# A change to a kernel

A Trainium2 kernel in raw Bass. Each change is traced through the code before it is run; then its result is given, and at the end why.

## The inputs

From the reference program:

~~~python
D_MODEL = 1024
BATCH = 1
SEQ = 256
DEPTH = 2
F32 = jnp.float32
N_EVEN = (DEPTH + 1) // 2
N_ODD = DEPTH // 2
EPS = 1e-6
ROPE_THETA = 500000.0
HG_DIM = 128
HG_WIDTH = D_MODEL // 2
HG_HEADS = HG_WIDTH // HG_DIM
HG_CHUNK = 64
NSA_HD = 64
NSA_WIDTH = D_MODEL // 2
NSA_HEADS = NSA_WIDTH // NSA_HD
NSA_KV = 2
CMP_LEN = 32
CMP_STRIDE = 16
CMP_HIDDEN = 256
SEL_LEN = 64
SEL_TOPN = 8
NSA_WINDOW = 512
NSA_QBLOCK = 64
FORCE_BONUS = 1e4
SWA_HD = 64
SWA_HEADS = D_MODEL // SWA_HD
SWA_KV = 2
SWA_WINDOW = 128
SWA_QBLOCK = 128
N_GROUPS = 4
EXP_PER_GROUP = 8
N_EXPERTS = N_GROUPS * EXP_PER_GROUP
TOP_K = 2
EXPERT_FF = 512
MOE_BLOCK = 256
EV_PROJ = 4 * HG_WIDTH + NSA_WIDTH + 6 * NSA_KV * NSA_HD + 3 * NSA_HEADS
OD_PROJ = SWA_HEADS * SWA_HD + 2 * SWA_KV * SWA_HD
kernel_name = 'hybrid_hgrn2_nsa_swa_hmoe'
~~~

The reference program's inputs, by name, type and shape:

~~~text
x: float32 [1, 256, 1024]
ev_norm: float32 [1, 1024]
ev_w_in: float32 [1, 1024, 3352]
hg_lb_logits: float32 [2, 512]
hg_out_gain: float32 [1, 128]
nsa_q_gain: float32 [1, 64]
nsa_k_gain: float32 [1, 3, 64]
nsa_cmp_pe: float32 [1, 2, 32, 64]
nsa_cmp_w1: float32 [1, 2, 2048, 256]
nsa_cmp_w2: float32 [1, 2, 256, 64]
ev_w_out: float32 [1, 1024, 1024]
od_norm: float32 [1, 1024]
od_w_in: float32 [1, 1024, 1280]
swa_q_gain: float32 [1, 64]
swa_k_gain: float32 [1, 64]
swa_sinks: float32 [1, 16]
od_w_out: float32 [1, 1024, 1024]
moe_norm: float32 [2, 1024]
moe_w_grp: float32 [2, 1024, 4]
moe_b_grp: float32 [2, 4]
moe_w_exp: float32 [2, 1024, 32]
moe_b_exp: float32 [2, 32]
moe_w_gate: float32 [2, 32, 1024, 512]
moe_w_up: float32 [2, 32, 1024, 512]
moe_w_down: float32 [2, 32, 512, 1024]
~~~

## The kernel

This version passes the check below. Parts that the changes do not touch are left out, as marked.

~~~python
from contextlib import ExitStack
import numpy as np
import concourse.bass as bass
from concourse import mybir
P = 128
S = 256
TT = S // P
D = 1024
KD = D // P
EPS = 1e-6
HG_H, HG_D = 4, 128
HGW = HG_H * HG_D
HD = 64
# ... lines 14 to 16 left out
SW_H, SW_G = 16, 2
N_EXP, N_GRP, FF = 32, 4, 512
NR = N_GRP + N_EXP
CAP = 32
QE = 4
# ... lines 22 to 27 left out
QC = 3 * QE
# ... lines 29 to 39 left out
NEG = -1.0e30
# ... lines 41 to 48 left out
def columns(parts):
    at, out = 0, {}
    for name, n in parts:
        out[name] = (at, at + n)
        at += n
    return out, at
SMALL, SMALL_N = columns([
    ("g0", KD), ("g1", KD), ("g2", KD), ("g3", KD), ("lb", 2 * HG_H), ("hgg", HG_D),
    ("qg", HD), ("kcg", HD), ("ksg", HD), ("kwg", HD), ("sqg", HD), ("skg", HD),
    ("pe", 2 * CMP_LEN // 2), ("sink", SW_H), ("rb0", NR), ("rb1", NR),
    ("rw0", KD * NR), ("rw1", KD * NR), ("w2", 2 * 2 * HD)])
SMALL_FIRST = SMALL["lb"][1]
TABLE, TABLE_N = columns([
    ("id", P), ("ones", P), ("tri", P), ("lvl", (LEVELS - 2) * P), ("causal", 2 * P), ("window", 2 * P),
# ... lines 63 to 69 stand in the diff
        def sb(name, shape, dt=F):
            return ctx.enter_context(nc.sbuf_tensor(name, shape, dt))
        def sem(name):
            return ctx.enter_context(nc.semaphore(name))
        ring = sb("ring", [P, NRING, CW])
        SM = sb("SM", [P, SMALL_N])
        TB = sb("TB", [P, TABLE_N])
        x = sb("x", [P, TT, D])
        xn = sb("xn", [P, TT, D])
        probT = sb("probT", [P, 2, 1024])
# ... lines 80 to 87 left out
        hT = side[2][:, 0:2048].rearrange("p (k t) -> p k t", k=KD)
        prob = side[2][:, 2048:4096].rearrange("p (b c) -> p b c", b=2)
        at = 0
# ... lines 91 to 105 left out
        rank = sb("rank", [P, TT, N_EXP])
# ... lines 107 to 109 left out
        PS = ctx.enter_context(nc.psum_tensor("PS", [P, 8, 512], F))
# ... lines 111 to 129 left out
        squares = xn[:, 1, 512:1024]
        qT_free = qT[:, NH // 2:, :].rearrange("p a t -> p (a t)")
        vbd = qT_free[:, 0:512].rearrange("p (g h d) -> p g h d", g=2, h=4)
        pcT = qT_free[:, 512:1024].rearrange("p (g a t) -> p g a t", g=2, a=TT)
        flat = heads[:, :, :, :].rearrange("p a h d -> p (a h d)")
        kcd = flat[0:16, 768:1024].rearrange("p (g r d) -> p g r d", g=2, r=2)
# ... lines 136 to 141 stand in the diff
        silu, hid, hidT = scr6[:, 0, :, :], scr6[:, 1, :, :], scr6[:, 2, :, :]
        pick, pickw = scr6[:, 3, :, :], scr6[:, 4, :, :]
        pickT = scr[:, 5 * S:6 * S]
        def buffer(n):
            return ring[:, n, :] if n < NRING else side[n - NRING][:, :]
        def sm(name, parts=P):
            return SM[0:parts, SMALL[name][0]:SMALL[name][1]]
        def tb(name, parts=P):
            return TB[0:parts, TABLE[name][0]:TABLE[name][1]]
        ident = tb("id")
        ST, _ = columns([("ssq", 2), ("var", 2), ("rs", 2), ("nt", 8), ("eps", 1), ("lbm", 4), ("lbe", 8),
                         ("lbs", 4), ("lb", 4),
# ... lines 154 to 160 stand in the diff
        ident_loaded, small_loaded = sem("ident_loaded"), sem("small_loaded")
        xT_loaded = [sem(f"xT_loaded{half}") for half in range(2)]
        gained_dve, gained_act = sem("gained_dve"), sem("gained_act")
# ... lines 164 to 166 left out
        first_landed = [sem(f"first_landed{h}") for h in range(HG_H - 1)] + [w_landed[0]]
        chunk_done = sem("chunk_done")
        zeroed = sem("zeroed")
# ... lines 170 to 175 stand in the diff
        gate_parts_ready, gates_done = sem("gate_parts_ready"), sem("gates_done")
        raw_done, heads_projected = sem("raw_done"), sem("heads_projected")
        hv_done, hgate_done = sem("hv_done"), sem("hgate_done")
# ... lines 179 to 192 left out
        scored, masked, shifted, exped = sem("scored"), sem("masked"), sem("shifted"), sem("exped")
        prob_turned, probT_ready, pv_done, o_done = (sem("prob_turned"), sem("probT_ready"), sem("pv_done"),
                                                     sem("o_done"))
        hg_o, hg_sq, hg_ssq, hg_rs, cat_ready = (sem("hg_o"), sem("hg_sq"), sem("hg_ssq"), sem("hg_rs"),
                                                 sem("cat_ready"))
        cat_turned, catT_ready, out_done = sem("cat_turned"), sem("catT_ready"), sem("out_done")
        routed, grp_shift, grp_exp, e2_shift, e2_exp = (sem("routed"), sem("grp_shift"), sem("grp_exp"),
                                                        sem("e2_shift"), sem("e2_exp"))
        chosen, ranked, route_ready = sem("chosen"), sem("ranked"), sem("route_ready")
        m_pick, m_pickw_turned, m_pickT = sem("m_pick"), sem("m_pickw_turned"), sem("m_pickT")
# ... lines 203 to 211 left out
        U1 = len(even_units)
# ... lines 213 to 231 left out
        def _(sp):
# ... lines 233 to 248 left out
            def quads(base, first, layer):
                done, slots = DONE_MOE[layer], MOE_SLOT[layer]
                at = 0 if first is None else first
                def row(j, i):
                    return weights[bass.ds(base + j + QC * (i % QUADS), 1)].rearrange("a p n -> p (a n)")
                def again(j, i):
                    sp.wait_ge(chunk_done, done - QC + QC * i + (QC if j == 5 else j + 1))
                    load(slots[j], row(j, i))
                def last_of(i):
                    sp.wait_ge(chunk_done, done + 6 - QC + QC * i)
# ... lines 259 to 262 left out
                for j in range(EARLY):
                    again(j, at + 1)
                last_of(at + 1)
                for j in range(EARLY, QC - 1):
                    again(j, at + 1)
                with sp.Fori(at + 2, end) as i:
                    last_of(i)
                    for j in range(QC - 1):
# ... lines 271 to 273 left out
            for c in range(1, EV_CHUNKS):
                if c == 2:
                    sp.dma_start(TB[:, 2 * P:TABLE_N], table[:, 2 * P:TABLE_N]).then_inc(tables_loaded, 16)
                    sp.dma_start(SM[:, SMALL_FIRST:SMALL_N], small[:, SMALL_FIRST:SMALL_N]).then_inc(tables_loaded, 16)
                if c >= NRING:
# ... lines 279 to 285 stand in the diff
                    sp.wait_ge(ssq_ready, 2 * TT)
                load(MOE_SLOT[0][j], weights[MOE0 + j])
            end0 = quads(MOE0, None, 0)
            for k in range(OD_CHUNKS):
                sp.wait_ge(chunk_done, DONE_ODD - QC + QC * end0 + k + 1)
                load(ODD_SLOT[k], weights[ODD0 + k])
# ... lines 292 to 298 stand in the diff
                    sp.wait_ge(ssq_ready, 4 * TT)
                load(MOE_SLOT[1][j], weights[MOE1 + j])
            end1 = quads(MOE1, end0, 1)
# ... lines 302 to 306 left out
        def _(pool):
            pool.memset(s("eps"), EPS).then_inc(zeroed, 1)
# ... lines 309 to 329 left out
            for lv in range(1, LEVELS - 1):
# ... lines 331 to 335 left out
                pool.tensor_tensor(r[:, :, 0, :], r[:, :, 0, :], a[:, :, 1, m - 1:m].broadcast_to([P, nb, m]),
                                   ALU.add).then_inc(pool_step, 1)
                n += 1
                pool.wait_ge(pool_step, n)
                pool.tensor_tensor(a[:, :, 1, :], a[:, :, 1, :], a[:, :, 0, m - 1:m].broadcast_to([P, nb, m]),
                                   ALU.add).then_inc(sums_ready, 1)
# ... lines 342 to 348 left out
            pool.wait_ge(hT_turned, 2 * TT + 1)
# ... lines 350 to 355 left out
        def _(pe):
            def landed(c):
                pe.wait_ge(w_landed[even_slot(c)], 16 * (c // NRING + 1))
                return buffer(even_slot(c))
            def odd_landed(k, iters):
                slot = ODD_SLOT[k]
                pe.wait_ge(w_landed[slot], 16 * (loads_before(slot, 0) + 1) + 16 * iters)
                return buffer(slot)
# ... lines 364 to 369 left out
                return buffer(slot)
            def turn_tokens(u, t, half, iters=None):
# ... lines 372 to 378 stand in the diff
                tr.then_inc(hT_turned, 1)
            def hT_complete(u, t, half):
                pe.wait_ge(hT_halves[half], TT * u + t + 1)
            def project(w, bank, t, n, ks=range(KD)):
                for k in ks:
                    mm = pe.matmul(PS[:, bank, 0:n], hT[:, k, t * P:(t + 1) * P], w[:, k, 0:n],
                                   start=(k == 0), stop=(k == KD - 1))
                return mm
            def project_T(w, bank0):
                for h in range(HG_H):
                    for k in range(KD):
                        if h == 0 and k % 4 == 0:
                            hT_complete(0, 1, k // 4)
                        mm = pe.matmul(PS[:, bank0 + h // 2, (h % 2) * S:(h % 2 + 1) * S],
                                       w[:, k, h * P:(h + 1) * P], hT[:, k, :],
                                       start=(k == 0), stop=(k == KD - 1))
                return mm
            def cols(w):
                return w.rearrange("p (k n) -> p k n", k=KD)
# ... lines 398 to 417 left out
            def scores(u):
                if u >= 1:
                    pe.wait_ge(masked, u)
                _, _, t, h0, n = units[u]
# ... lines 422 to 426 left out
                mm.then_inc(scored, 1)
# ... lines 428 to 435 left out
            def values(u):
                _, _, t, h0, n = units[u]
# ... lines 438 to 455 left out
            def turn_keys(layer):
                ks, kb = (4, 2) if layer == 0 else (2, 0)
# ... lines 458 to 468 left out
            def turn_cat(layer, t):
                pe.wait_ge(cat_ready, TT * layer + t + 1)
                b = 0 if t else 6
                for k in range(KD):
                    tr = pe.transpose(PS[:, b + k // 4, (k % 4) * P:(k % 4 + 1) * P],
                                      cat[:, t, k * P:(k + 1) * P], ident)
                tr.then_inc(cat_turned, 1)
            def out_projection(layer, t, half, c, iters, ks=range(KD)):
                w = cols(landed(c + half) if layer == 0 else odd_landed(c + half, iters))
                if half == 0:
                    pe.wait_ge(catT_ready, 2 * (TT * layer + t + 1))
                mm = project(w, (4 if t else 6) + half, t, 512, ks)
                if KD - 1 in ks:
                    mm.then_inc(chunk_done if t else out_done, 1)
            def heads_of(w, q, n):
                return project(w, groups[q][4], groups[q][0], n)
            def project_first():
                w = ring[:, 0, :].rearrange("p (h k n) -> p h k n", h=HG_H, k=KD)
                for h in range(HG_H):
# ... lines 488 to 496 left out
                    if h == 2:
                        pe.wait_ge(ident_loaded, 16)
                        pe.wait_ge(rs_spread, TT)
                        for t in range(TT):
                            tr = pe.matmul(PS[:, 0, t * P:(t + 1) * P], tb("ones"), rs_diag[:, t, :],
# ... lines 502 to 534 left out
            heads_of(w, 3, 512).then_inc(chunk_done, 1)
# ... lines 536 to 540 left out
            for l in range(half):
                for kv in range(2):
# ... lines 543 to 547 left out
                    if l == half - 1:
                        mm.then_inc(chunk_done, 1)
# ... lines 550 to 574 left out
            project(w_values, 4, 1, 512).then_inc(chunk_done, 1)
# ... lines 576 to 596 left out
            project(w, 7, 1, 512).then_inc(chunk_done, 1)
# ... lines 598 to 634 left out
            out_projection(0, 0, 0, 9, None)
            turn_probs(5)
            values(4)
            values(5)
# ... lines 639 to 669 stand in the diff
                    for k in range(4):
                        for t in range(TT):
                            d = 4 * half + k
                            mm = pe.matmul(PS[:, half, k * P:(k + 1) * P], xn[:, t, d * P:(d + 1) * P],
                                           pick[:, t, :], start=(t == 0), stop=(t == TT - 1))
                    mm.then_inc(m_gathered, 1)
                    if half == 0:
                        pe.wait_ge(m_pick, i + 1 + layer)
                        for t in range(TT):
                            tr = pe.transpose(PS[:, 2, t * P:(t + 1) * P], pickw[:, t, :], ident)
                        tr.then_inc(m_pickw_turned, 1)
                pe.wait_ge(m_pickT, i + 1)
                for e in range(QE):
                    b = 2 + e % 2
                    tok = slice(e * CAP, (e + 1) * CAP)
                    for up in range(2):
# ... lines 686 to 693 left out
                        mm.then_inc(chunk_done, 1)
                    pe.wait_ge(m_hid, QE * i + e + 1)
                    pe.transpose(PS[:, b, 2 * P:3 * P], hid[:, e % 2, :], ident).then_inc(m_hid_turned, 1)
                    w = moe_landed(layer, i, 3 * e + 2).rearrange("p (f n) -> p f n", f=4)
                    pe.wait_ge(m_hidT, QE * i + e + 1)
# ... lines 699 to 703 left out
                    mm.then_inc(chunk_done, 1)
                pe.wait_ge(m_y, 2 * QE * i + 2 * QE)
# ... lines 706 to 720 left out
            end0 = experts(0, 0)
# ... lines 722 to 729 left out
            heads_of(w, G1 + 1, 256).then_inc(chunk_done, 1)
# ... lines 731 to 737 left out
            heads_of(wq0, G1 + 4, 512).then_inc(chunk_done, 1)
# ... lines 739 to 743 left out
            heads_of(wq1, G1 + 5, 512).then_inc(chunk_done, 1)
# ... lines 745 to 774 left out
        def _(act):
            steps = [0]
            def link(ins):
                steps[0] += 1
                ins.then_inc(act_step, 1)
                act.wait_ge(act_step, steps[0])
            def banks(b, n):
                return PS[:, b:b + n, :].rearrange("p b c -> p (b c)")
            def rsqrt(dst, src, done, scale=1.0, bias=0.0):
                link(act.activation(dst, src, ACT.Ln, bias=bias, scale=scale))
                act.activation(dst, dst, ACT.Exp, scale=-0.5).then_inc(done, 1)
            def norm(u, t, iters=None):
                if u == 0:
                    act.wait_ge(x_loaded[t], 16)
                    if t == 0:
                        act.wait_ge(zeroed, 1)
# ... lines 791 to 797 stand in the diff
                rsqrt(s("rs")[:, t:t + 1], s("ssq")[:, t:t + 1], rs_ready, 1.0 / D, s("eps"))
            def evacuate_hT(u, t):
                half = 1 - u % 2
# ... lines 801 to 807 stand in the diff
                act.wait_ge(xT_loaded[half], 16)
                for k in range(4 * half + 2, 4 * half + 4):
                    ins = act.activation(xg[:, k, :], xT[:, k, :], ACT.Copy, scale=sm("g0")[:, k:k + 1])
# ... lines 811 to 815 left out
            act.dma_start(TB[:, 0:2 * P], table[:, 0:2 * P]).then_inc(ident_loaded, 16)
# ... lines 817 to 819 left out
            norm(0, 0)
            norm(0, 1)
            act.wait_ge(rs_turned, 1)
            act.activation(rsT, PS[:, 0, 0:S], ACT.Copy).then_inc(rsT_ready, 1)
# ... lines 824 to 826 left out
            act.activation(hkf, probT[:, 0, :], ACT.Sigmoid, scale=-1.0).then_inc(keep_ready, 1)
# ... lines 828 to 830 left out
            for h in range(HG_H):
                ins = act.activation(lsum[:, h, :], lsum[:, h, :], ACT.Ln, bias=s("lb")[:, h:h + 1],
                                     scale=s("omlb")[:, h:h + 1])
            link(ins)
            act.activation(s("rcp")[:, 0:1], s("eps"), ACT.Copy).then_inc(logf_ready, 1)
            act.preload_act_table_set(LN_EXP)
            act.wait_ge(chunk_done, 2)
            act.activation(hq[:, :, :].rearrange("p h t -> p (h t)"), banks(6, 2), ACT.Copy).then_inc(hq_ready, 1)
# ... lines 839 to 850 left out
            def take_heads(q, bank_done, count):
                t, lo, hi, _, b = groups[q]
                act.wait_ge(bank_done, count)
                n = (hi - lo) * HD
                scale = 1.0
                if q >= G1:
                    act.wait_ge(rs_refined, t + 1)
                    scale = s("rs")[:, t:t + 1]
                act.activation(heads[:, t, lo:hi, :], PS[:, b, 0:n].rearrange("p (k d) -> p k d", k=hi - lo), ACT.Copy,
                               scale=scale)
# ... lines 861 to 863 left out
                act.activation(squares[:, 0:n], PS[:, b, 0:n], ACT.Square, scale=scale).then_inc(head_sq, 1)
# ... lines 865 to 869 left out
            def evacuate_queries(n, q, bank):
                act.wait_ge(q_turned, n)
                t, lo = groups[q][0:2]
                act.activation(qT[:, lo // 2:lo // 2 + 4, t * P:(t + 1) * P],
                               PS[:, bank, :].rearrange("p (a t) -> p a t", a=4), ACT.Copy).then_inc(q_read, 1)
            def evacuate_keys(layer):
                ks, kb = (4, 2) if layer == 0 else (2, 0)
                act.wait_ge(k_turned, layer + 1)
                act.activation(kT_hi[64:P, 0:ks, :].rearrange("p a t -> p (a t)"),
                               PS[64:P, kb:kb + ks // 2, :].rearrange("p b c -> p (b c)"),
                               ACT.Copy).then_inc(kT_act, 1)
# ... lines 881 to 891 left out
            def evacuate_probs(u):
                act.wait_ge(prob_turned, u + 1)
                act.activation(probT[:, u % 2, :], banks(2, 2), ACT.Copy).then_inc(probT_ready, 1)
            def evacuate_cat(layer, t):
                act.wait_ge(cat_turned, TT * layer + t + 1)
                act.activation(hT[:, 4:8, t * P:(t + 1) * P],
                               PS[:, 1 if t else 7, :].rearrange("p (k t) -> p k t", k=4),
                               ACT.Copy).then_inc(catT_ready, 1)
# ... lines 900 to 907 left out
            act.wait_ge(chunk_done, 4)
            act.activation(hidden_parts, PS[:, 5, 0:S], ACT.Copy).then_inc(gate_parts_ready, 1)
            decays(4)
            act.wait_ge(gates_done, 1)
            act.activation(gate[:, :, :, :].rearrange("p a h b -> p a (h b)"),
                           PS[:, 5, S:S + 64].rearrange("p (a n) -> p a n", a=TT)[:, :, 0:24],
                           ACT.Exp, scale=-1.0).then_inc(gates_read, 1)
# ... lines 915 to 921 left out
            act.wait_ge(chunk_done, 7)
            act.activation(hidden_parts, PS[:, 5, 0:CMP_HID], ACT.Copy).then_inc(cmp_parts, 1)
# ... lines 924 to 935 left out
            act.activation(hv[:, 0, :], PS[:, 4, :], ACT.Copy).then_inc(hv_ready, 1)
# ... lines 937 to 942 left out
            act.wait_ge(chunk_done, 8)
            act.activation(hv[:, 1, :], PS[:, 4, :], ACT.Copy).then_inc(hv_ready, 1)
# ... lines 945 to 947 left out
            act.activation(pcf, pcf, ACT.Exp, scale=HD ** -0.5).then_inc(cmp_exp, 1)
# ... lines 949 to 952 left out
            act.wait_ge(chunk_done, 9)
# ... lines 954 to 957 left out
            act.activation(pcT[:, :, :, :].rearrange("p g a t -> p (g a t)"), PS[:, 5, :],
                           ACT.Copy).then_inc(pcT_ready, 1)
# ... lines 960 to 963 left out
            act.activation(osq, banks(6, 2), ACT.Square).then_inc(hg_sq, 1)
            evacuate_probs(2)
            act.wait_ge(hg_ssq, 1)
            rsqrt(s("gr"), s("gs"), hg_rs)
            exps(4)
            evacuate_probs(3)
            evacuate_cat(0, 0)
            exps(5)
# ... lines 972 to 982 stand in the diff
                act.activation(s("e2"), s("e2"), ACT.Exp).then_inc(e2_exp, 1)
            def products_done(layer, i, j):
                act.wait_ge(chunk_done, DONE_MOE[layer] + j + 1 + QC * i)
            def quad(layer, i):
                act.wait_ge(m_pickw_turned, i + 1)
                act.activation(pickT[:, :], PS[:, 2, 0:S], ACT.Copy).then_inc(m_pickT, 1)
                for e in range(QE):
# ... lines 990 to 992 left out
                    for q in range(2):
                        ins = act.activation(yq[e * CAP:(e + 1) * CAP, q * 256:(q + 1) * 256],
                                             PS[q * CAP:(q + 1) * CAP, 4 + e % 2, 0:256], ACT.Copy)
# ... lines 996 to 1006 left out
            end0 = experts(0, 0)
# ... lines 1008 to 1046 left out
        def _(dve):
            steps = [0]
            def link(ins):
                steps[0] += 1
                ins.then_inc(dve_step, 1)
                dve.wait_ge(dve_step, steps[0])
            def tt(o, a, b, op):
                return dve.tensor_tensor(o, a, b, op)
            def last(ap, n):
                return ap.unsqueeze(len(ap.shape)).broadcast_to(list(ap.shape) + [n])
# ... lines 1057 to 1060 left out
            def mean(v, n, done):
                dve.tensor_scalar(v, v, 1.0 / n, EPS, ALU.mult, ALU.add).then_inc(done, 1)
# ... lines 1063 to 1066 left out
            def norm(u, t):
                dve.wait_ge(ssq_ready, TT * u + t + 1)
                link(dve.tensor_scalar(s("var")[:, t:t + 1], s("ssq")[:, t:t + 1], 1.0 / D, EPS, ALU.mult, ALU.add))
                dve.wait_ge(rs_ready, TT * u + t + 1)
                refine(s("rs")[:, t:t + 1], s("var")[:, t:t + 1], s("nt")[:, t:t + 1])
                if u == 0:
                    dve.tensor_scalar(rs_diag[:, t, :], ident, s("rs")[:, t:t + 1], None,
                                      ALU.mult).then_inc(rs_spread, 1)
                elif u == 2:
                    dve.tensor_copy(s("var")[:, t:t + 1], s("rs")[:, t:t + 1]).then_inc(rs_refined, 1)
                else:
                    dve.tensor_scalar(xn[:, t, :], x[:, t, :], s("rs")[:, t:t + 1], None,
                                      ALU.mult).then_inc(xn_ready, 1)
            def evacuate_hT(u, t):
                half = u % 2
                dve.wait_ge(hT_turned, 2 * TT * (u - 1) + 2 * t + half + 1)
                g = sm("g%d" % u)[:, 4 * half:4 * half + 4]
                tt(hT[:, 4 * half:4 * half + 4, t * P:(t + 1) * P],
                   PS[:, 2 * t + half, :].rearrange("p (k t) -> p k t", k=4), last(g, P),
                   ALU.mult).then_inc(hT_halves[half], 1)
            dve.wait_ge(small_loaded, 16)
            for half in range(2):
                dve.wait_ge(xT_loaded[half], 16)
                ks = slice(4 * half, 4 * half + 2)
# ... lines 1091 to 1098 left out
            for half in range(2):
                ks = slice(4 * half, 4 * half + 4)
# ... lines 1101 to 1154 left out
            def normalise_heads(q):
                t, lo, hi, gains, _ = groups[q]
# ... lines 1157 to 1165 left out
                tmp = [rots[:, j * 64:j * 64 + n * 8].rearrange("p (h c) -> p h c", h=n) for j in range(4)]
# ... lines 1167 to 1173 left out
            def evacuate_keys(layer):
                ks, kb = (4, 2) if layer == 0 else (2, 0)
# ... lines 1176 to 1224 left out
            tmp = [rots[0:16, j * 16:(j + 1) * 16].rearrange("p (h c) -> p h c", h=2) for j in range(4)]
# ... lines 1226 to 1237 left out
            def front(u):
                layer, _, t, h0, n = units[u]
                w = width(u)
                b = u % 2
                dve.wait_ge(scored, u + 1)
# ... lines 1243 to 1247 left out
                tt(pr, banks(0, 2).rearrange("p (h c) -> p h c", h=n), mid(mask, n), ALU.add).then_inc(masked, 1)
# ... lines 1249 to 1256 left out
            def finish(u):
# ... lines 1258 to 1264 left out
                if layer == 1:
# ... lines 1266 to 1268 left out
                    dst = cat[:, t, h0 * HD:(h0 + n) * HD].rearrange("p (b h c) -> p b h c", b=nb, h=4)
                    tt(dst, o[:, :, :, 0:HD], last(rc2, HD), ALU.mult).then_inc(o_done, 1)
                else:
                    link(dve.reciprocal(rc2, o[:, :, :, HD]))
                    link(tt(rc, rc, gate[:, t, h0:h0 + n, br + 1], ALU.mult))
                    tt(weighted[:, 0:nb, :, :], o[:, :, :, 0:HD], last(rc2, HD), ALU.mult).then_inc(o_done, 1)
                    dve.wait_ge(o_done, u + 1)
                    dst = cat[:, t, HGW + h0 * HD:HGW + (h0 + n) * HD]
# ... lines 1277 to 1286 left out
            tt(pch, pch, last(s("cm"), 16), ALU.subtract).then_inc(cmp_shift, 1)
# ... lines 1288 to 1316 left out
            link(dve.tensor_reduce(s("gs"), osq.rearrange("p (h d) -> p h d", d=HG_D), AX.X, ALU.add))
# ... lines 1318 to 1320 left out
            refine(s("gr"), s("gs"), s("nt"))
            link(tt(og.rearrange("p (h d) -> p h d", d=HG_D), banks(6, 2).rearrange("p (h d) -> p h d", d=HG_D),
                    last(s("gr"), HG_D), ALU.mult))
            dve.wait_ge(hgate_gained, 2)
            tt(cat[:, :, 0:HGW], og.rearrange("p (a n) -> p a n", a=TT), hgate, ALU.mult).then_inc(cat_ready, 1)
            finish(2)
            front(5)
            def evacuate_cat(layer, t):
# ... lines 1329 to 1404 stand in the diff
                dve.wait_ge(e2_exp, layer + 1)
                link(dve.tensor_scalar(s("w1"), s("e2"), 1.0, None, ALU.add))
                link(dve.reciprocal(s("w1"), s("w1")))
                link(tt(s("w2"), s("e2"), s("w1"), ALU.mult))
                tt(s("w1"), s("w1"), s("gsum"), ALU.mult)
                link(tt(s("w2"), s("w2"), s("gsum"), ALU.mult))
# ... lines 1411 to 1423 stand in the diff
                lf = loop_f[:, layer:layer + 1]
                link(dve.tensor_scalar(lf, s("np"), float(QUADS), float(QUADS), ALU.mult, ALU.add))
                if layer == 1:
                    link(tt(lf, lf, loop_f[:, 0:1], ALU.add))
                dve.tensor_copy(loop_end[0:1, layer:layer + 1], lf[0:1, :]).then_inc(route_ready, 1)
            def quad(layer, i):
                g = sm("g%d" % (2 * layer + 1))
                for half in range(2):
                    dve.wait_ge(m_gathered, 2 * i + half + 1)
                    tt(gatherT[:, 4 * half:4 * half + 4, :], PS[:, half, :].rearrange("p (k c) -> p k c", k=4),
                       last(g[:, 4 * half:4 * half + 4], P), ALU.mult).then_inc(m_gatherT, 1)
                pick_quad((i + 1) % QUADS, i + 2 + layer)
                for e in range(QE):
                    b = 2 + e % 2
                    dve.wait_ge(m_silu, QE * i + e + 1)
                    tt(hid[:, e % 2, :], silu[:, e % 2, :], PS[:, b, P:2 * P], ALU.mult).then_inc(m_hid, 1)
                    dve.wait_ge(m_hid_turned, QE * i + e + 1)
                    dve.tensor_copy(hidT[:, e % 2, :], PS[:, b, 2 * P:3 * P]).then_inc(m_hidT, 1)
                    dve.wait_ge(chunk_done, DONE_MOE[layer] + 3 * e + 3 + QC * i)
# ... lines 1443 to 1446 left out
                for n in range(4):
                    dve.wait_ge(m_comb, 4 * i + n + 1)
                    xs = x[:, n // 2, (n % 2) * 512:(n % 2 + 1) * 512]
                    tt(xs, xs, PS[:, 6 + n % 2, :], ALU.add).then_inc(m_acc[n // 2], 1)
# ... lines 1451 to 1459 left out
            end0 = experts(0, 0)
# ... lines 1461 to 1481 left out
            dve.memset(s("rcp"), 0.0).then_inc(cat_ready, 1)
# ... lines 1483 to 1490 left out
            dve.memset(s("rcp"), 0.0).then_inc(cat_ready, 1)
# ... lines 1492 to 1535 left out
def kernel(**inputs):
# ... lines 1537 to 1541 left out
    hgq, hgf, hgi, hgg, nq, kc, vc, ks, vs, kw, vw, gt = [w[:, cut[n]:cut[n + 1]] for n in range(12)]
# ... lines 1543 to 1557 left out
    for layer, base in ((0, MOE0), (1, MOE1)):
# ... lines 1559 to 1563 left out
    odd = np.concatenate([chunked(sw[:, SW_H * HD:]), chunked(sw[:, :SW_H * HD]), chunked(a["od_w_out"][0])])
# ... lines 1565 to 1567 left out
    sm = {"g0": col(a["ev_norm"][0]), "g1": col(a["moe_norm"][0]), "g2": col(a["od_norm"][0]),
# ... lines 1569 to 1576 left out
    for layer in range(2):
        sm["rb%d" % layer] = rows(np.concatenate([a["moe_b_grp"][layer], a["moe_b_exp"][layer]]))
        rw = np.concatenate([a["moe_w_grp"][layer], a["moe_w_exp"][layer]], 1)
# ... lines 1580 to 1591 left out
~~~

## The check

Each version is built for the chip and then run in the instruction-level simulator with its race detector on. The run must end, and the outputs must be finite and agree with the reference within bounds. A version can fail by a data race, a semaphore race, a deadlock, NaN or inf, wrong values, a read of memory that it has not written, or a refusal by the build. The simulator fills memory that was never written with NaN and refuses most reads of bytes that still belong to an earlier tile. The race detector takes semaphore waits and drains, with what follows from them, as order. Queue order serves between TensorE's matmuls and transposes, except in the row-tile case below; on another engine it does not order a compute instruction's write after an earlier compute instruction's read, whatever the distance. It also counts as data races, when nothing orders them, two engines on one PSUM bank and 32-partition quadrant, reads included; two matmuls from different row tiles of one tiling mode into one bank and quadrant; and two Pool instructions in which different Q7 cores both read or both write the same 16 partitions, the cores being counted from each operand's start partition. A wait on an engine's compute instruction covers its earlier compute instructions. Most reads of SBUF or PSUM bytes last written under another tensor's name are refused, padding included.

## Change 1, to the kernel above

~~~diff
--- before.py
+++ after.py
@@ -63,7 +63,7 @@
     ("cadd", TT * 16), ("cmul", TT * 16), ("cos", TT * 8), ("sin", TT * 8), ("ccos", 8), ("csin", 8),
     ("iota", CAP), ("rev", N_EXP), ("bd", 4), ("sum", 64), ("fold", 32), ("thr", MAXP - 1)])
 def build(nc, weights, small, table, x_in, xT_in, out):
-    F, I32 = mybir.dt.float32, mybir.dt.int32
+    F, I32, U32 = mybir.dt.float32, mybir.dt.int32, mybir.dt.uint32
     ALU, ACT, AX = mybir.AluOpType, mybir.ActivationFunctionType, mybir.AxisListType
     ctx = ExitStack()
     with ctx:
@@ -136,6 +136,7 @@
         pc = flat[:, 1024:1280].rearrange("p (a h n) -> p a h n", a=TT, h=NH)
         rt = flat[:, 1280:1280 + 5 * TT * N_EXP].rearrange("p (r a e) -> p r a e", r=5, a=TT)
         lg = flat[:, 1280 + 5 * TT * N_EXP:1280 + 5 * TT * N_EXP + TT * NR].rearrange("p (a n) -> p a n", a=TT)
+        hT1 = probT[:, 1, :].rearrange("p (k t) -> p k t", k=KD)
         gatherT = probT[:, 0, :].rearrange("p (k c) -> p k c", k=KD)
         yq = probT[:, 1, :]
         scr6 = scr[:, :].rearrange("p (b a c) -> p b a c", b=6, a=2)
@@ -154,7 +155,7 @@
                          ("omlb", 4), ("hs", 32), ("hr", 32), ("nm", 16), ("rmax", 16), ("es", 32), ("rc", 16),
                          ("cm", 16), ("cd", 16), ("gs", 8), ("gr", 8), ("sink8", 16), ("gm", 2),
                          ("ge", 8), ("gsum", 2), ("m1", 2), ("m2", 2), ("w1", 2), ("w2", 2),
-                         ("e2", 2), ("gk", 8), ("km", 2), ("cmx", 1), ("over", 8), ("np", 1), ("rcp", 2)])
+                         ("e2", 2), ("gk", 8), ("km", 2), ("idx", 4), ("ssqa", 1), ("vara", 1), ("cmx", 1), ("over", 8), ("np", 1), ("rcp", 2)])
         def s(name, parts=P):
             return st[0:parts, ST[name][0]:ST[name][1]]
         x_loaded, tables_loaded = [sem(f"x_loaded{t}") for t in range(TT)], sem("tables_loaded")
@@ -170,6 +171,8 @@
         dve_step, act_step, pool_step = sem("dve_step"), sem("act_step"), sem("pool_step")
         x_ready, ssq_ready, rs_ready, xn_ready = sem("x_ready"), sem("ssq_ready"), sem("rs_ready"), sem("xn_ready")
         rs_refined = sem("rs_refined")
+        quarter_done, last_turned, last_hT = sem("quarter_done"), sem("last_turned"), sem("last_hT")
+        ssq_part, var_part, rs_last = sem("ssq_part"), sem("var_part"), sem("rs_last")
         hT_turned, hT_halves = sem("hT_turned"), [sem("hT_first_half"), sem("hT_second_half")]
         lb_sub, lb_exp, lb_ready = sem("lb_sub"), sem("lb_exp"), sem("lb_ready")
         hq_ready, gates_read = sem("hq_ready"), sem("gates_read")
@@ -279,7 +282,7 @@
                     sp.wait_ge(chunk_done, c - NRING + 1)
                 load(even_slot(c), weights[c])
             free0 = [(chunk_done, 5), (chunk_done, 6), (chunk_done, 7), (chunk_done, 8), (chunk_done, 9),
-                     (cat_ready, 1), (scored, U1), (chunk_done, 10), (chunk_done, 11), (routed, 1), (m_pick, 1)]
+                     (cat_ready, 1), (scored, U1), (chunk_done, 10), (chunk_done, 11), (routed, 2), (m_pick, 1)]
             for j, (free, count) in enumerate(free0):
                 sp.wait_ge(free, count)
                 if free is routed:
@@ -292,7 +295,7 @@
             odd = DONE_ODD + QC * end0
             free1 = [(chunk_done, odd - 4), (chunk_done, odd - 3), (chunk_done, odd + 1), (chunk_done, odd + 2),
                      (chunk_done, odd + 3), (chunk_done, odd), (scored, len(units)), (chunk_done, odd + 4),
-                     (chunk_done, odd + 5), (routed, 2), (m_pick, end0 + 2)]
+                     (chunk_done, odd + 5), (routed, 4), (m_pick, end0 + 2)]
             for j, (free, count) in enumerate(free1):
                 sp.wait_ge(free, count)
                 if free is routed:
@@ -372,7 +375,7 @@
                 if u == 2:
                     pe.wait_ge(m_acc[t], iters * 2)
                 else:
-                    pe.wait_ge(x_ready, 2 * TT * (u // 2) + 2 * t + half + 1)
+                    pe.wait_ge(x_ready, 5 * (u // 2) + 2 * t + half + 1)
                 for k in range(4 * half, 4 * half + 4):
                     tr = pe.transpose(PS[:, 2 * t + half, (k % 4) * P:(k % 4 + 1) * P],
                                       x[:, t, k * P:(k + 1) * P], ident)
@@ -639,31 +642,59 @@
             out_projection(0, 0, 1, 9, None, range(KD // 2))
             turn_cat(0, 1)
             out_projection(0, 0, 1, 9, None, range(KD // 2, KD))
+            def out_quarter(layer, n, c, iters):
+                w = cols(landed(c + 1) if layer == 0 else odd_landed(c + 1, iters))
+                at = 512 - 256 * (2 - n)
+                for k in range(KD):
+                    mm = pe.matmul(PS[:, 7 if n else 5, 0:256], hT[:, k, P:2 * P], w[:, k, at:at + 256],
+                                   start=(k == 0), stop=(k == KD - 1))
+                mm.then_inc(chunk_done if n else quarter_done, 1)
+            def turn_last(u, n):
+                pe.wait_ge(x_ready, 5 * (u // 2) + 4 + n)
+                for k in (4 + 2 * n, 5 + 2 * n):
+                    tr = pe.transpose(PS[:, 0 if n else 3, (k % 2) * P:(k % 2 + 1) * P],
+                                      x[:, 1, k * P:(k + 1) * P], ident)
+                tr.then_inc(last_turned if n else hT_turned, 1)
+            def keep_running(n):
+                for _ in range(n):
+                    pe.matmul(PS[:, 2, :], ident, TB[:, 0:512], start=True, stop=True)
             def router(layer, c, iters):
+                u = 2 * layer + 1
+                rw = sm("rw%d" % layer).rearrange("p (k n) -> p k n", k=KD)
+                def logits(t, ks):
+                    for k in ks:
+                        mm = pe.matmul(PS[:, 4 if t else 6, t * 64:t * 64 + NR], hT1[:, k, :] if t else hT[:, k, 0:P],
+                                       rw[:, k, :], start=(k == 0), stop=(k == KD - 1))
+                    return mm
                 out_projection(layer, 1, 0, c, iters)
-                u = 2 * layer + 1
                 turn_tokens(u, 0, 0)
                 turn_tokens(u, 0, 1)
-                out_projection(layer, 1, 1, c, iters, range(KD // 2))
+                out_quarter(layer, 0, c, iters)
                 turn_tokens(u, 1, 0)
-                out_projection(layer, 1, 1, c, iters, range(KD // 2, KD))
-                rw = sm("rw%d" % layer).rearrange("p (k n) -> p k n", k=KD)
-                for t in range(TT):
-                    for half in range(2):
-                        if (t, half) == (1, 1):
-                            turn_tokens(u, 1, 1)
-                        hT_complete(u, t, half)
-                        for k in range(4 * half, 4 * half + 4):
-                            mm = pe.matmul(PS[:, 6, t * 64:t * 64 + NR], hT[:, k, t * P:(t + 1) * P], rw[:, k, :],
-                                           start=(k == 0), stop=(k == KD - 1))
-                mm.then_inc(routed, 1)
-                pe.wait_ge(chosen, layer + 1)
+                hT_complete(u, 0, 0)
+                logits(0, range(4))
+                hT_complete(u, 0, 1)
+                logits(0, range(4, KD)).then_inc(routed, 1)
+                turn_last(u, 0)
+                out_quarter(layer, 1, c, iters)
+                hT_complete(u, 1, 0)
+                logits(1, range(4))
+                hT_complete(u, 1, 1)
+                logits(1, (4, 5))
+                turn_last(u, 1)
+                pe.wait_ge(last_hT, layer + 1)
+                logits(1, (6, 7)).then_inc(routed, 1)
                 m = rt[:, 0, :, :]
+                pe.wait_ge(chosen, 2 * layer + 1)
                 pe.matmul(PS[:, 7, 0:32], tb("tri"), m[:, 0, :], start=True, stop=True)
-                pe.matmul(PS[:, 7, 32:64], tb("tri"), m[:, 1, :], start=True, stop=False)
-                pe.matmul(PS[:, 7, 32:64], tb("ones"), m[:, 0, :], start=False, stop=True)
-                pe.matmul(PS[:, 7, 64:96], tb("ones"), m[:, 0, :], start=True, stop=False)
-                pe.matmul(PS[:, 7, 64:96], tb("ones"), m[:, 1, :], start=False, stop=True).then_inc(ranked, 1)
+                pe.matmul(PS[:, 7, 32:64], tb("ones"), m[:, 0, :], start=False, stop=False, skip_group_check=True)
+                pe.matmul(PS[:, 7, 64:96], tb("ones"), m[:, 0, :], start=False, stop=False, skip_group_check=True)
+                keep_running(2)
+                pe.wait_ge(chosen, 2 * layer + 2)
+                pe.matmul(PS[:, 7, 32:64], tb("tri"), m[:, 1, :], start=False, stop=True, skip_group_check=True)
+                pe.matmul(PS[:, 7, 64:96], tb("ones"), m[:, 1, :], start=False, stop=True,
+                          skip_group_check=True).then_inc(ranked, 1)
+                pe.wait_ge(xn_ready, TT * (layer + 1))
             def quad(layer, i):
                 pe.wait_ge(m_onehot, i + 1 + layer)
                 for half in range(2):
@@ -791,7 +822,7 @@
                 elif u == 2:
                     act.wait_ge(m_acc[t], iters * 2)
                 else:
-                    act.wait_ge(x_ready, 2 * TT * (u // 2) + 2 * t + 2)
+                    act.wait_ge(x_ready, 5 * (u // 2) + 2 * t + 2)
                 act.activation(prob[:, t, :], x[:, t, :], ACT.Square,
                                accum_out=s("ssq")[:, t:t + 1]).then_inc(ssq_ready, 1)
                 act.wait_ge(ssq_ready, TT * u + t + 1)
@@ -801,7 +832,8 @@
                 act.wait_ge(hT_turned, 2 * TT * (u - 1) + 2 * t + half + 1)
                 g = sm("g%d" % u)
                 for k in range(4 * half, 4 * half + 4):
-                    ins = act.activation(hT[:, k, t * P:(t + 1) * P], PS[:, 2 * t + half, (k % 4) * P:(k % 4 + 1) * P],
+                    dst = hT1[:, k, :] if u % 2 and t else hT[:, k, t * P:(t + 1) * P]
+                    ins = act.activation(dst, PS[:, 2 * t + half, (k % 4) * P:(k % 4 + 1) * P],
                                          ACT.Copy, scale=g[:, k:k + 1])
                 ins.then_inc(hT_halves[half], 1)
             def gain_half(half):
@@ -972,11 +1004,21 @@
             evacuate_probs(4)
             evacuate_probs(5)
             def router(layer):
+                u = 2 * layer + 1
                 evacuate_cat(layer, 1)
-                norm(2 * layer + 1, 0)
-                evacuate_hT(2 * layer + 1, 0)
-                evacuate_hT(2 * layer + 1, 1)
-                norm(2 * layer + 1, 1)
+                norm(u, 0)
+                evacuate_hT(u, 0)
+                evacuate_hT(u, 1)
+                act.wait_ge(x_ready, 5 * layer + 4)
+                act.activation(prob[:, 1, 0:768], x[:, 1, 0:768], ACT.Square, accum_out=s("ssqa")).then_inc(ssq_part, 1)
+                act.wait_ge(x_ready, 5 * layer + 5)
+                act.activation(prob[:, 1, 768:D], x[:, 1, 768:D], ACT.Square,
+                               accum_out=s("ssq")[:, 1:2]).then_inc(ssq_ready, 1)
+                act.wait_ge(ssq_ready, TT * u + 2)
+                act.wait_ge(var_part, layer + 1)
+                rsqrt(s("rs")[:, 1:2], s("ssq")[:, 1:2], rs_ready, 1.0 / D, s("vara"))
+                act.wait_ge(rs_last, layer + 1)
+                act.activation(xn[:, 1, :], x[:, 1, :], ACT.Copy, scale=s("rs")[:, 1:2]).then_inc(xn_ready, 1)
                 act.wait_ge(grp_shift, layer + 1)
                 act.activation(s("ge"), s("ge"), ACT.Exp).then_inc(grp_exp, 1)
                 act.wait_ge(e2_shift, layer + 1)
@@ -1329,76 +1371,113 @@
                 dve.wait_ge(cat_turned, TT * layer + t + 1)
                 dve.tensor_copy(hT[:, 0:4, t * P:(t + 1) * P],
                                 PS[:, 0 if t else 6, :].rearrange("p (k t) -> p k t", k=4)).then_inc(catT_ready, 1)
-            def add_mixer(layer, t, first_chunk, iters):
-                for half in range(2):
-                    if t == 0:
-                        dve.wait_ge(out_done, 2 * layer + half + 1)
-                    else:
-                        n = first_chunk + half + 1
-                        dve.wait_ge(chunk_done, n if iters is None else iters * QC + n)
-                    xs = x[:, t, half * 512:(half + 1) * 512]
-                    tt(xs, xs, PS[:, (4 if t else 6) + half, :], ALU.add).then_inc(x_ready, 1)
+            def add_half(layer, t, half, first_chunk, iters):
+                if t == 0:
+                    dve.wait_ge(out_done, 2 * layer + half + 1)
+                else:
+                    n = first_chunk + 1
+                    dve.wait_ge(chunk_done, n if iters is None else iters * QC + n)
+                xs = x[:, t, half * 512:(half + 1) * 512]
+                tt(xs, xs, PS[:, (4 if t else 6) + half, :], ALU.add).then_inc(x_ready, 1)
+            def add_quarter(layer, n, first_chunk, iters):
+                if n == 0:
+                    dve.wait_ge(quarter_done, layer + 1)
+                else:
+                    c = first_chunk + 2
+                    dve.wait_ge(chunk_done, c if iters is None else iters * QC + c)
+                xs = x[:, 1, 512 + 256 * n:768 + 256 * n]
+                tt(xs, xs, PS[:, 7 if n else 5, 0:256], ALU.add).then_inc(x_ready, 1)
+            def evacuate_last(layer, n):
+                if n == 0:
+                    dve.wait_ge(hT_turned, 2 * TT * 2 * layer + 4)
+                else:
+                    dve.wait_ge(last_turned, layer + 1)
+                ks = slice(4 + 2 * n, 6 + 2 * n)
+                tt(hT1[:, ks, :], PS[:, 0 if n else 3, 0:2 * P].rearrange("p (k t) -> p k t", k=2),
+                   last(sm("g%d" % (2 * layer + 1))[:, ks], P), ALU.mult
+                   ).then_inc(last_hT if n else hT_halves[1], 1)
             evacuate_cat(0, 0)
             finish(3)
             finish(4)
             finish(5)
             dve.wait_ge(o_done, U1)
             dve.memset(s("rcp"), 0.0).then_inc(cat_ready, 1)
-            def first_of_max(logits, top, rev, key, keymax):
-                for t in range(TT):
-                    ins = dve.scalar_tensor_tensor(key[:, t, :], logits[:, t, :], top[:, t:t + 1], rev,
-                                                   ALU.is_equal, ALU.mult)
-                link(ins)
-                link(dve.tensor_reduce(keymax, key, AX.X, ALU.max))
-            def pick_quad(q, n):
+            def one_hots(q, n):
                 rk = rank[:, :, bass.ds(QE * q, QE)]
                 pk = pick[:, :, :].rearrange("p a (e c) -> p a e c", e=QE)
                 iota = tb("iota").unsqueeze(1).unsqueeze(1).broadcast_to([P, TT, QE, CAP])
                 tt(pk, last(rk, CAP), iota, ALU.is_equal).then_inc(m_onehot, 1)
                 dve.wait_ge(m_onehot, n)
+            def weigh_picks(q, n):
+                rk = rank[:, :, bass.ds(QE * q, QE)]
+                pk = pick[:, :, :].rearrange("p a (e c) -> p a e c", e=QE)
                 tt(pickw[:, :, :].rearrange("p a (e c) -> p a e c", e=QE), pk,
                    last(wexp[:, :, bass.ds(QE * q, QE)], CAP), ALU.mult).then_inc(m_pick, 1)
                 dve.tensor_scalar(rk, rk, float(-CAP), None, ALU.add).then_inc(m_lowered, 1)
                 dve.wait_ge(m_lowered, n)
+            def pick_quad(q, n):
+                one_hots(q, n)
+                weigh_picks(q, n)
+            def choose(layer, t):
+                rb, rev = sm("rb%d" % layer), tb("rev")
+                lm, o1, m = rt[:, 1, t, :], rt[:, 3, t, :], rt[:, 0, t, :]
+                top, at = rt[:, 2, t, 0:8], rt[:, 2, t, 8:16].bitcast(U32)
+                gk = s("gk")[:, t * N_GRP:(t + 1) * N_GRP]
+                gm, km, idx = s("gm")[:, t:t + 1], s("km")[:, t:t + 1], s("idx")[:, 2 * t:2 * t + 2]
+                dve.wait_ge(routed, 2 * layer + t + 1)
+                link(dve.scalar_tensor_tensor(lg[:, t, :], PS[:, 4 if t else 6, t * 64:t * 64 + NR],
+                                              s("rs")[:, t:t + 1], rb, ALU.mult, ALU.add))
+                lgrp = lg[:, t, 0:N_GRP]
+                link(dve.tensor_reduce(gm, lgrp, AX.X, ALU.max))
+                link(dve.scalar_tensor_tensor(gk, lgrp, gm, rev[:, 0:N_GRP], ALU.is_equal, ALU.mult))
+                link(dve.tensor_reduce(km, gk, AX.X, ALU.max))
+                link(dve.tensor_scalar(gk, gk, km, NEG, ALU.not_equal, ALU.mult))
+                link(tt(lm.rearrange("p (g e) -> p g e", g=N_GRP),
+                        lg[:, t, N_GRP:NR].rearrange("p (g e) -> p g e", g=N_GRP),
+                        last(gk, N_EXP // N_GRP), ALU.add))
+                link(dve.max(top, lm))
+                link(dve.max_index(at, top, lm))
+                link(dve.tensor_scalar(idx, at[:, 0:2], -1.0, 64.0, ALU.mult, ALU.add))
+                link(dve.tensor_scalar(o1, rev, idx[:, 0:1], None, ALU.is_equal))
+                dve.scalar_tensor_tensor(m, rev, idx[:, 1:2], o1, ALU.is_equal, ALU.add).then_inc(chosen, 1)
             def router(layer, first_chunk, iters, build):
+                u = 2 * layer + 1
                 evacuate_cat(layer, 1)
-                add_mixer(layer, 0, first_chunk, iters)
-                norm(2 * layer + 1, 0)
-                evacuate_hT(2 * layer + 1, 0)
-                add_mixer(layer, 1, first_chunk, iters)
-                evacuate_hT(2 * layer + 1, 1)
-                norm(2 * layer + 1, 1)
-                dve.wait_ge(routed, layer + 1)
-                rb = sm("rb%d" % layer)
+                for half in range(2):
+                    add_half(layer, 0, half, first_chunk, iters)
+                norm(u, 0)
+                evacuate_hT(u, 0)
+                add_half(layer, 1, 0, first_chunk, iters)
+                add_quarter(layer, 0, first_chunk, iters)
+                dve.wait_ge(ssq_part, layer + 1)
+                dve.tensor_scalar(s("vara"), s("ssqa"), 1.0 / D, EPS, ALU.mult, ALU.add).then_inc(var_part, 1)
+                evacuate_last(layer, 0)
+                choose(layer, 0)
+                add_quarter(layer, 1, first_chunk, iters)
+                evacuate_last(layer, 1)
+                v, y, tmp = s("var")[:, 1:2], s("rs")[:, 1:2], s("nt")[:, 1:2]
+                dve.wait_ge(var_part, layer + 1)
+                dve.wait_ge(ssq_ready, TT * u + 2)
+                link(dve.scalar_tensor_tensor(v, s("ssq")[:, 1:2], 1.0 / D, s("vara"), ALU.mult, ALU.add))
+                dve.wait_ge(rs_ready, TT * u + 2)
+                link(dve.scalar_tensor_tensor(tmp, y, -0.5, v, ALU.mult, ALU.mult))
+                link(tt(tmp, tmp, y, ALU.mult))
+                dve.scalar_tensor_tensor(y, tmp, 1.5, y, ALU.add, ALU.mult).then_inc(rs_last, 1)
+                dve.wait_ge(rs_last, layer + 1)
+                choose(layer, 1)
+                ge = s("ge").rearrange("p (a n) -> p a n", a=TT)
+                tt(ge, lg[:, :, 0:N_GRP], last(s("gm"), N_GRP), ALU.subtract).then_inc(grp_shift, 1)
+                tops = rt[:, 2, :, :]
+                tt(s("e2").unsqueeze(2), tops[:, :, 1:2], tops[:, :, 0:1], ALU.subtract).then_inc(e2_shift, 1)
+                dve.wait_ge(chosen, 2 * layer + 2)
+                dve.wait_ge(ranked, layer + 1)
                 for t in range(TT):
-                    ins = dve.scalar_tensor_tensor(lg[:, t, :], PS[:, 6, t * 64:t * 64 + NR], s("rs")[:, t:t + 1], rb,
-                                                   ALU.mult, ALU.add)
+                    ins = dve.scalar_tensor_tensor(rank[:, t, :], PS[:, 7, t * 32:(t + 1) * 32], 1.0, rt[:, 0, t, :],
+                                                   ALU.add, ALU.mult)
                 link(ins)
-                lgrp = lg[:, :, 0:N_GRP]
-                link(dve.tensor_reduce(s("gm"), lgrp, AX.X, ALU.max))
-                ge = s("ge").rearrange("p (a n) -> p a n", a=TT)
-                tt(ge, lgrp, last(s("gm"), N_GRP), ALU.subtract).then_inc(grp_shift, 1)
-                gk = s("gk").rearrange("p (a n) -> p a n", a=TT)
-                rev = tb("rev")
-                first_of_max(lgrp, s("gm"), rev[:, 0:N_GRP], gk, s("km"))
-                for t in range(TT):
-                    ins = dve.tensor_scalar(gk[:, t, :], gk[:, t, :], s("km")[:, t:t + 1], NEG, ALU.not_equal, ALU.mult)
-                link(ins)
-                lm, key, o1, o2 = rt[:, 1, :, :], rt[:, 2, :, :], rt[:, 3, :, :], rt[:, 4, :, :]
-                for t in range(TT):
-                    ins = tt(lm[:, t, :].rearrange("p (g e) -> p g e", g=N_GRP),
-                             lg[:, t, N_GRP:NR].rearrange("p (g e) -> p g e", g=N_GRP),
-                             last(gk[:, t, :], N_EXP // N_GRP), ALU.add)
-                link(ins)
-                link(dve.tensor_reduce(s("m1"), lm, AX.X, ALU.max))
-                first_of_max(lm, s("m1"), rev, key, s("km"))
-                link(tt(o1, key, last(s("km"), N_EXP), ALU.is_equal))
-                link(dve.scalar_tensor_tensor(lm, o1, 3.0 * NEG, lm, ALU.mult, ALU.add))
-                link(dve.tensor_reduce(s("m2"), lm, AX.X, ALU.max))
-                tt(s("e2"), s("m2"), s("m1"), ALU.subtract).then_inc(e2_shift, 1)
-                first_of_max(lm, s("m2"), rev, key, s("km"))
-                link(tt(o2, key, last(s("km"), N_EXP), ALU.is_equal))
-                tt(rt[:, 0, :, :], o1, o2, ALU.add).then_inc(chosen, 1)
+                one_hots(0, build)
+                o1, o2 = rt[:, 3, :, :], rt[:, 4, :, :]
+                tt(o2, rt[:, 0, :, :], o1, ALU.subtract)
                 dve.wait_ge(grp_exp, layer + 1)
                 link(dve.tensor_reduce(s("gsum"), ge, AX.X, ALU.add))
                 link(dve.reciprocal(s("gsum"), s("gsum")))
@@ -1411,13 +1490,7 @@
                 tt(o1, o1, last(s("w1"), N_EXP), ALU.mult)
                 link(tt(o2, o2, last(s("w2"), N_EXP), ALU.mult))
                 link(tt(wexp[:, :, :], o1, o2, ALU.add))
-                dve.wait_ge(chosen, layer + 1)
-                dve.wait_ge(ranked, layer + 1)
-                for t in range(TT):
-                    ins = dve.scalar_tensor_tensor(rank[:, t, :], PS[:, 7, t * 32:(t + 1) * 32], 1.0, rt[:, 0, t, :],
-                                                   ALU.add, ALU.mult)
-                link(ins)
-                pick_quad(0, build)
+                weigh_picks(0, build)
                 link(dve.tensor_reduce(s("cmx"), PS[:, 7, 64:96], AX.X, ALU.max))
                 link(tt(s("over")[:, 0:MAXP - 1], s("cmx").broadcast_to([P, MAXP - 1]), tb("thr"), ALU.is_gt))
                 link(dve.tensor_reduce(s("np"), s("over")[:, 0:MAXP - 1], AX.X, ALU.add))
~~~

### Trace

1. Hunks in order.
 - `U32` is added, `hT1` is named over `probT[:, 1, :]`, and `idx`, `ssqa` and `vara` are added (6 columns, 24 bytes per partition).
 - Six semaphores are added.
 - The SP waits on `routed` become 2 and 4.
 - `x_ready` now has stride 5 per layer.
 - On PE: quarter projections into banks 5 and 7, `turn_last` into banks 3 and 0, `keep_running` into bank 2, logits in banks 6 and 4, and ranking in bank 7 in two phases.
 - On ACT: the t=1 half of hT goes to `hT1`, the square is split 768/256, and ACT writes `xn[:, 1, :]`.
 - On DVE: `add_half`, `add_quarter`, `evacuate_last`, `choose` with `max` and `max_index`, and `pick_quad` cut in two.

2. `x_ready` counts. In layer 0, `add_half` for t=0 gives 1 and 2, `add_half(1,0)` gives 3, and the quarters give 4 and 5. PE waits 1, 2, 3, then 4+n = 4 and 5. ACT waits 2, 4 and 5. In layer 1, u//2 = 1 gives 6 to 10, with `norm(3, 0)` waiting for 7. All match.

3. `hT_turned` counts. u=1 gives 1, 2, 3, and `turn_last(u, 0)` gives 4; u=2 gives 5 to 8; u=3 gives 9 to 12. `evacuate_last(layer, 0)` waits `2 * TT * 2 * layer + 4`, which is 4 and 12. `hT_halves[1]` still gains two per u, so `hT_complete(1,1,1)` waits 4 and `hT_complete(3,1,1)` waits 8. The last pair uses `last_turned` and `last_hT`, one per layer. These agree.

4. Can the engines wait in a circle?
 - PE issues both t=0 turns, quarter 0, turn (1,0), logits 0, `turn_last(u, 0)`, quarter 1, logits 1 for k 0 to 5, `turn_last(u, 1)`, then logits 1 for k 6 and 7.
 - DVE's `ssq_part` wait needs ACT past `evacuate_hT(u, 1)`. That needs turn (1,0), whose `x_ready` 3 is already issued by DVE.
 - `choose(layer, 0)` needs only `routed` 2·layer+1, ahead of quarter 1 on PE.
 - ACT's `var_part` and `rs_last` come from DVE before `choose(layer, 1)`, and DVE's `ranked` wait follows both `chosen` increments.
 - PE's final `xn_ready` needs no later PE work. No cycle appears.

5. PSUM reuse.
 - Bank 7 held the t=0 second half, read by `add_half` before `x_ready` 2, which PE awaited at turn (0,1) before quarter 1 writes there. Bank 6 is freed by the same wait.
 - Bank 4 takes t=1 logits after `x_ready` 3, the end of its projection read.
 - `turn_last(u, 1)` takes bank 0, whose ACT evacuation PE awaited through `hT_complete(u, 0, 0)`.
 - `keep_running` takes bank 2 after `hT_complete(u, 1, 0)`, ACT's evacuation of that bank.
 - Rank matmuls enter bank 7 after `x_ready` 5, when `add_quarter` 1 has read it. Concurrent DVE reads of 3, 5 and 6 meet PE writes in other banks.

6. Does splitting the rank groups lose a sum? The first matmul has `start=True` on columns 0:32 and clears the whole bank. The Trainium skill's page on PSUM says a matmul without the first flag overwrites where the bit is clear and adds where it is set. So `ones·m0` overwrites 32:64 and 64:96, then `tri·m1` and `ones·m1` add. `keep_running` clears only bank 2. The sums equal the old ones. For t=1 logits, `start` occurs only at k=0, and the transposes in between touch banks 3 and 0, so bank 4's sum survives.

7. `hT1` storage. Its last users are PE value products reading `probT`. ACT and DVE write `hT1` after `hT_turned` 3 and 4, and waiting on those PE instructions covers the earlier PE reads. Every k is written before its logits: ACT writes 0..3, DVE 4..5 and 6..7. The later `yq` writes follow PE work issued after the logits. Keeping t=1 out of `hT` also leaves `hT[:, :, P:2P]` intact for quarter 1, which is still to run.

8. SP's overwrite of side[2]. The slot holds `hT` and `prob`. `routed` 2 covers all logits and projections, and `ssq_ready` 4 covers both split squares, including the one marked by `ssq_part`. Layer 1 uses 4 and 8. `chunk_done` still gets one increment per weight chunk, because quarter 0 signals `quarter_done`.

9. The norm for token tile 1. `vara` = ssqa/D + EPS; ACT takes Ln(ssq/D + vara) and DVE forms v the same way. The Newton step is y·(1.5 − 0.5·v·y²), and each dependent step is linked. ACT awaits its own `ssq_ready` and `var_part` before reading, and `rs_last` before writing `xn`. `rs_last` comes from DVE after `last_turned`, so earlier DVE and PE uses of `xn` are covered. `xn_ready` has one increment from DVE and one from ACT per layer; PE awaits the totals 2 and 4, which need both.

10. `choose`. Row 2 of `rt` holds values in 0:8 and uint32 indices in 8:16, disjoint per t. `gk` becomes 0 for the chosen group and −1e30 elsewhere, so the top 8 are that group's eight experts. `max`, `max_index`, the index conversion and `o1` are each linked. The scalars are float32 [P,1]. The sum m = second + first, and later o2 = m − o1. `e2` = top1 − top0 matches m2 − m1.

11. Does 64 − index name the right column of `rev`? The old code needs `rev` positive and decreasing to pick the first maximum, but its base is set on the host in left-out lines. If the base is 64 the masks are exact; if it were 32 no expert would match. Nothing printed contradicts 64.

12. `rt` is written earlier than before, at the first `routed`. That wait covers PE's earlier reads of `heads`. The t=0 mask is read by PE while DVE writes only t=1 rows, so the bytes differ.

13. `keep_running` reads `TB[:, 0:512]`. Columns 0:256 come with the identity load, and 256 onwards come in the DMA that also brings `tri`. The table wait stands in left-out lines, and `tri` needs the same one.

14. `one_hots` runs after the linked `rank` write and waits for `m_onehot`. `weigh_picks` lowers `rank` only after that, and `wexp` is linked before it. The unlinked o2 is covered by the links on `gsum` before its use. The `cmx` read of bank 7 still precedes the `gatherT` increments that PE's expert products need before `m_comb` work reaches bank 7.

15. Counts, banks and aliases close. The riskiest new access is quarter 1's write to bank 7 beside DVE's reads, closed by PE's wait on `x_ready` 2. The remaining doubt is the constant 64 against the unseen `rev` table. The forecast is a pass.

Verdict before the run: it passes the check (chance of passing: 80 in 100).

### Result

The version passed the check. It also gave the right result on a Trainium2 chip.

## Why change 1 passed

A near version failed with a data race:

~~~text
RaceCondition: Single-core race (core 0)
READ(side2) without proper synchronization with prior op WRITE(side2) which is Activation instruction #127, but this READ is only synchronized with Activation instructions through #126.
Prior Instruction I-3666 : ACT Activation wait:S[hT_turned]>=3 out=[dt.float32@side2_set+128:[[4096, 128], [1, 128]]] in=[dt.float32@PS_set+1024:[[4096, 128], [1, 128]], 0, dt.float32@SM_set+8:[[1504, 128], [1, 1]], 0] func=ActivationFunctionType.Copy 
[cut]
~~~

From that version to this one:

~~~diff
--- before.py
+++ after.py
@@ -137,4 +137,5 @@
         rt = flat[:, 1280:1280 + 5 * TT * N_EXP].rearrange("p (r a e) -> p r a e", r=5, a=TT)
         lg = flat[:, 1280 + 5 * TT * N_EXP:1280 + 5 * TT * N_EXP + TT * NR].rearrange("p (a n) -> p a n", a=TT)
+        hT1 = probT[:, 1, :].rearrange("p (k t) -> p k t", k=KD)
         gatherT = probT[:, 0, :].rearrange("p (k c) -> p k c", k=KD)
         yq = probT[:, 1, :]
@@ -663,5 +664,5 @@
                 def logits(t, ks):
                     for k in ks:
-                        mm = pe.matmul(PS[:, 4 if t else 6, t * 64:t * 64 + NR], hT[:, k, t * P:(t + 1) * P],
+                        mm = pe.matmul(PS[:, 4 if t else 6, t * 64:t * 64 + NR], hT1[:, k, :] if t else hT[:, k, 0:P],
                                        rw[:, k, :], start=(k == 0), stop=(k == KD - 1))
                     return mm
@@ -832,5 +833,6 @@
                 g = sm("g%d" % u)
                 for k in range(4 * half, 4 * half + 4):
-                    ins = act.activation(hT[:, k, t * P:(t + 1) * P], PS[:, 2 * t + half, (k % 4) * P:(k % 4 + 1) * P],
+                    dst = hT1[:, k, :] if u % 2 and t else hT[:, k, t * P:(t + 1) * P]
+                    ins = act.activation(dst, PS[:, 2 * t + half, (k % 4) * P:(k % 4 + 1) * P],
                                          ACT.Copy, scale=g[:, k:k + 1])
                 ins.then_inc(hT_halves[half], 1)
@@ -1392,5 +1394,5 @@
                     dve.wait_ge(last_turned, layer + 1)
                 ks = slice(4 + 2 * n, 6 + 2 * n)
-                tt(hT[:, ks, P:2 * P], PS[:, 0 if n else 3, 0:2 * P].rearrange("p (k t) -> p k t", k=2),
+                tt(hT1[:, ks, :], PS[:, 0 if n else 3, 0:2 * P].rearrange("p (k t) -> p k t", k=2),
                    last(sm("g%d" % (2 * layer + 1))[:, ks], P), ALU.mult
                    ).then_inc(last_hT if n else hT_halves[1], 1)
~~~

The change issues quarter 1 after `turn_tokens(u, 1, 0)` and `turn_last(u, 0)`. Quarter 1 still has to read the turned mixer output of token tile 1, `hT[:, k, P:2 * P]`, but those transposes already let ACT and DVE evacuate the next `hT` for the same tile. `hT1` keeps them apart: `dst = hT1[:, k, :] if u % 2 and t else hT[:, k, t * P:(t + 1) * P]` on ACT, `tt(hT1[:, ks, :], ...)` on DVE, and `hT1[:, k, :] if t` in `logits`.

The near version wrote into `hT`. Its message names I-3666, an ACT Copy waiting for `hT_turned>=3`, from PS+1024 (bank 2) to side2+128. With 256 columns per k, that is k=0, t=1. The third `hT_turned` comes before quarter 1, and PE waits for no `hT_halves` of tile 1 until after it. The reader is cut from the message; it is likely quarter 1's matmul. DVE's write of k=4, 5, released by `hT_turned` 4, had the same hazard.

The deciding rule is the checker's, shown by the message: a read must be ordered with another engine's write of the same bytes by semaphore waits and drains, with what follows from them. Here the wanted order is also read before overwrite, so a chip could project wrong data (not run). `probT[:, 1, :]` is free then, its value products having been issued earlier on PE.

The trace in hindsight. Step 7 decided it: keeping tile 1 out of `hT` leaves `hT[:, :, P:2P]` intact for quarter 1. Step 15 nevertheless names bank 7 as the riskiest access; the near run points to the `hT` bytes.

Step 6 is false in "the transposes in between touch banks 3 and 0". `turn_last(u, 0)`, bank 3, is issued before quarter 1 and so before every tile 1 logit. Only `turn_last(u, 1)`, bank 0, stands between k=0 and k=7. Bank 4's sum survives either way.

Step 11 guessed the base of `rev` from left-out host lines, and step 13 rested on a left-out table wait. The correct outputs and the race-free run settle both for the tested inputs.

To carry over. When a projection is split and its last part is issued after transposes for the next stage, check whether the evacuations those transposes release overwrite the operand the last part still reads, and whether a separate buffer or a wait keeps them apart.
